# A change to a kernel

A Trainium2 kernel in Tile. Each change is traced through the code before it is run; then its result is given, and at the end why.

## The inputs

From the reference program:

~~~python
D_MODEL = 1024
BATCH = 1
SEQ = 256
DEPTH = 2
PLE_DIM = 256
N_MIXERS = 2
D_FF = 2816
FFN_HALF = 0.5
MLA_HEADS = 16
MLA_Q_RANK = 512
MLA_KV_RANK = 256
MLA_NOPE = 64
MLA_ROPE = 32
MLA_V = 64
ROPE_THETA = 10000.0
FOX_HEADS = 16
FOX_HEAD_DIM = 64
Q_BLOCK = 128
EPS = 1e-6
N_MLA_LAYERS = (DEPTH + N_MIXERS - 1) // N_MIXERS
N_FOX_LAYERS = DEPTH // N_MIXERS
kernel_name = "hybrid_mla_fox_macaron_ple"
_drawn_inputs = setup_inputs
def setup_inputs(seed: int = 0) -> dict:
    key = jax.random.key(seed)
    ks = iter(jax.random.split(key, 40))
    def dense(shape, fan_in):
        return jax.random.normal(next(ks), shape, jnp.float32) * (fan_in ** -0.5)
    def gain(shape):
        return 1.0 + 0.1 * jax.random.normal(next(ks), shape, jnp.float32)
    x = jax.random.normal(next(ks), (BATCH, SEQ, D_MODEL), jnp.float32)
    p = jax.random.normal(next(ks), (DEPTH, BATCH, SEQ, PLE_DIM), jnp.float32)
    positions = jnp.broadcast_to(jnp.arange(SEQ, dtype=jnp.int32), (BATCH, SEQ))
    na, nf = N_MLA_LAYERS, N_FOX_LAYERS
    fox_in = 3 * FOX_HEADS * FOX_HEAD_DIM + FOX_HEADS
    return {
        "x": x,
        "p": p,
        "positions": positions,
        "g_ffn1": gain((DEPTH, D_MODEL)),
        "g_mix": gain((DEPTH, D_MODEL)),
        "g_ffn2": gain((DEPTH, D_MODEL)),
        "g_ple": gain((DEPTH, D_MODEL)),
        "ffn1_w_in": dense((DEPTH, D_MODEL, 2 * D_FF), D_MODEL),
        "ffn1_w_out": dense((DEPTH, D_FF, D_MODEL), D_FF),
        "ffn2_w_in": dense((DEPTH, D_MODEL, 2 * D_FF), D_MODEL),
        "ffn2_w_out": dense((DEPTH, D_FF, D_MODEL), D_FF),
        "ple_w_proj": dense((DEPTH, PLE_DIM, D_MODEL), PLE_DIM),
        "ple_w_gate": dense((DEPTH, D_MODEL, D_MODEL), D_MODEL),
        "mla_w_in": dense((na, D_MODEL, MLA_Q_RANK + MLA_KV_RANK + MLA_ROPE), D_MODEL),
        "mla_g_q_lat": gain((na, MLA_Q_RANK)),
        "mla_w_uq": dense((na, MLA_Q_RANK, MLA_HEADS * (MLA_NOPE + MLA_ROPE)), MLA_Q_RANK),
        "mla_g_kv_lat": gain((na, MLA_KV_RANK)),
        "mla_w_ukv": dense((na, MLA_KV_RANK, MLA_HEADS * (MLA_NOPE + MLA_V)), MLA_KV_RANK),
        "mla_g_qn": gain((na, MLA_NOPE + MLA_ROPE)),
        "mla_g_kn": gain((na, MLA_NOPE + MLA_ROPE)),
        "mla_w_o": dense((na, MLA_HEADS * MLA_V, D_MODEL), MLA_HEADS * MLA_V),
        "fox_w_in": dense((nf, D_MODEL, fox_in), D_MODEL),
        "fox_b_f": jax.random.uniform(next(ks), (nf, FOX_HEADS), jnp.float32, 1.0, 4.0),
        "fox_g_qn": gain((nf, FOX_HEAD_DIM)),
        "fox_g_kn": gain((nf, FOX_HEAD_DIM)),
        "fox_w_o": dense((nf, FOX_HEADS * FOX_HEAD_DIM, D_MODEL), FOX_HEADS * FOX_HEAD_DIM),
    }
def setup_inputs(seed=0):
    import zlib
    import numpy as np
    out = dict(_drawn_inputs(seed))
    spreads = {}
    factors = {'mla_g_q_lat': 3.313,
     'mla_g_qn': 3.42,
     'mla_g_kn': 3.447,
     'fox_g_qn': 3.148,
     'fox_g_kn': 2.779}
    for name, (base, spread) in spreads.items():
        noise = np.random.default_rng([zlib.crc32(name.encode()), seed]).standard_normal(out[name].shape)
        drawn = base * np.exp(spread * noise) if base else spread * noise
        out[name] = __import__('jax').numpy.asarray(drawn.astype(out[name].dtype))
    for name, factor in factors.items():
        out[name] = (out[name] * factor).astype(out[name].dtype)
    return out
~~~

## The kernel

This version passes the check below. Parts that the changes do not touch are left out, as marked.

~~~python
import math
from contextlib import ExitStack
import concourse.bass as bass
import concourse.tile as tile
from concourse import mybir
from concourse._compat import with_exitstack
from concourse.masks import make_identity
F32 = mybir.dt.float32
F32R = mybir.dt.float32r
I32 = mybir.dt.int32
AF = mybir.ActivationFunctionType
ALU = mybir.AluOpType
AX = mybir.AxisListType
P = 128
S = 256
D = 1024
KD = D // P
FF = 2816
KF = FF // P
EPS = 1e-6
NEG = -1e30
HALF = 0.5
HEADS = 16
NOPE = 64
ROPE = 32
QK = NOPE + ROPE
VD = 64
QR = 512
KVR = 256
THETA = 10000.0
FIELDS = 2048
PIECE = 1024
class Weights:
    def __init__(self, nc, raw, split, ahead):
# ... lines 35 to 52 stand in the diff
            hi = self.split.tile([P, PIECE], F32R, name="whi", tag="whi")
# ... lines 54 to 61 stand in the diff
        while self.next_split <= min(u, len(self.units) - 1):
            while self.next_load <= min(self.next_split + 2, len(self.units) - 1):
                self._load(self.next_load)
                self.next_load += 1
            self._split(self.next_split)
            self.next_split += 1
    def get(self):
        u = self.next_use
        self.next_use += 1
        self.prefetch(u + self.ahead)
        pieces = self.tiles.pop(u)
        def block(k):
            for k0, n, h, low in pieces:
                if k0 <= k < k0 + n:
                    return h[:, k - k0, :], low[:, k - k0, :]
        return block
@with_exitstack
def trunk(ctx: ExitStack, tc: tile.TileContext, a: dict, out: bass.AP):
    nc = tc.nc
    PSUM = bass.MemoryType.PSUM
    const = ctx.enter_context(tc.tile_pool(name="const", bufs=1))
    act = ctx.enter_context(tc.tile_pool(name="act", bufs=2))
    stat = ctx.enter_context(tc.tile_pool(name="stat", bufs=2))
    raw = ctx.enter_context(tc.tile_pool(name="raw", bufs=3))
    split = ctx.enter_context(tc.tile_pool(name="split", bufs=6))
    psa = ctx.enter_context(tc.tile_pool(name="psa", bufs=2, space=PSUM))
    psb = ctx.enter_context(tc.tile_pool(name="psb", bufs=4, space=PSUM))
    def pa():
        return psa.tile([P, 1024], F32, name="pa", tag="pa")
    def pb():
        return psb.tile([P, 512], F32, name="pb", tag="pb")
    w = Weights(nc, raw, split, 2)
    def ffn_units(w_in, w_out):
# ... lines 95 to 108 stand in the diff
    FOX_V = 2 * HEADS * 64
    FOX_COLS = 3 * HEADS * 64 + HEADS
# ... lines 111 to 118 stand in the diff
            o_units(a["mla_w_o"][0])
# ... lines 120 to 136 stand in the diff
        nc.tensor.matmul(ps, lhsT=hi, rhs=x[:, k, 1, :], start=False, stop=False, skip_group_check=True)
        nc.tensor.matmul(ps, lhsT=lo, rhs=x[:, k, 0, :], start=False, stop=stop, skip_group_check=True)
    def mm_x(ps, wt, x, k, tt, start, stop):
        t = slice(tt * P, (tt + 1) * P)
# ... lines 141 to 156 stand in the diff
    grope = const.tile([P, 2, ROPE], F32, name="grope")
    nc.scalar.dma_start(grope[:, 0, :], a["mla_g_qn"][0, NOPE:].partition_broadcast(P))
    nc.scalar.dma_start(grope[:, 1, :], a["mla_g_kn"][0, NOPE:].partition_broadcast(P))
    bfb = const.tile([P, HEADS], F32, name="bfb")
    nc.scalar.dma_start(bfb, a["fox_b_f"][0].partition_broadcast(P))
    ident = const.tile([P, P], F32, name="ident")
    make_identity(nc, ident)
    mean_d = const.tile([P, P], F32, name="mean_d")
# ... lines 165 to 172 left out
    mask = const.tile([P, 2 * P], F32, name="mask")
    nc.gpsimd.memset(mask, 0.0)
    nc.gpsimd.affine_select(
        out=mask[:, P:], in_=mask[:, P:], compare_op=ALU.is_ge, fill=NEG, base=0, pattern=[[-1, P]], channel_multiplier=1
    )
# ... lines 178 to 197 stand in the diff
        t = stat.tile([P, n], F32, name=f"rs_t{n}", tag=f"rs_t{n}", bufs=1)
        xh = stat.tile([P, n], F32, name=f"rs_x{n}", tag=f"rs_x{n}", bufs=1)
        nc.vector.tensor_scalar(o.bitcast(I32), x.bitcast(I32), -0.5, 1597463007.0, op0=ALU.mult, op1=ALU.add)
        nc.vector.tensor_scalar(xh, x, -0.5, None, op0=ALU.mult)
        for _ in range(3):
            tt_op(t, o, o, ALU.mult)
            tt_op(t, t, xh, ALU.mult)
            nc.vector.scalar_tensor_tensor(o, t, 1.5, o, op0=ALU.add, op1=ALU.mult)
    h = const.tile([P, KD, S], F32, name="h")
    class Norm:
        def __init__(self, which, layer):
            self.which, self.layer = which, layer
            self.x = act.tile([P, KD, 2, S], F32R, name="xa", tag="xa")
            self.acc = None
        def chunk(self, dp):
            for c in (2 * dp, 2 * dp + 1):
                g = gain(self.which, self.layer, c)
                nc.scalar.activation(self.x[:, c, 0, :], h[:, c, :], AF.Copy, scale=g)
                nc.vector.scalar_tensor_tensor(
                    self.x[:, c, 1, :], h[:, c, :], g, self.x[:, c, 0, :].bitcast(F32), op0=ALU.mult, op1=ALU.subtract
                )
# ... lines 219 to 225 stand in the diff
            tt_op(ss, self.acc[:, 0, :], self.acc[:, 1, :], ALU.add)
            return ss
        def spread(self):
            ss = self.total()
            ms = pb()
            nc.tensor.matmul(ms[:, :S], lhsT=mean_d, rhs=ss, start=True, stop=True)
            x = stat.tile([P, S], F32, name="ms", tag="ms", bufs=1)
            nc.vector.tensor_scalar(x, ms[:, :S], EPS, None, op0=ALU.add)
            r = stat.tile([P, S], F32, name="r", tag="r")
            rsqrt(x, S, r)
            return r
        def by_token(self):
            ss = self.total()
            ms = pb()
            for tt in range(2):
                nc.tensor.matmul(
                    ms[:, tt : tt + 1], lhsT=ss[:, tt * P : (tt + 1) * P], rhs=mean_d[:, 0:1], start=True, stop=True
                )
            x = stat.tile([P, 2], F32, name="mst", tag="mst", bufs=1)
            nc.vector.tensor_scalar(x, ms[:, :2], EPS, None, op0=ALU.add)
            return x
    def two(r):
        return r.unsqueeze(1).broadcast_to([P, 2, S])
    def ffn(norm, after, fpool):
        x = norm.x
        hid = fpool.tile([P, KF, 2, S], F32R, name="hid", tag="hid", bufs=1)
# ... lines 252 to 270 stand in the diff
            hf = fpool.tile([P, 2, S], F32, name="hf", tag="hf")
# ... lines 272 to 293 stand in the diff
            sp = pb()
            nc.tensor.matmul(sp[:, :P], lhsT=qt[:dk, hd, :P], rhs=kt[:dk, hd, :P], start=True, stop=True)
            nc.tensor.matmul(sp[:, P : 3 * P], lhsT=qt[:dk, hd, P:], rhs=kt[:dk, hd, :], start=True, stop=True)
            sm = pool.tile([P, 3 * P], F32, name="sm", tag="sm", bufs=3)
            mx = pool.tile([P, 8], F32, name="mx", tag="mx", bufs=4)
            for tt, (c0, c1) in enumerate(((0, P), (P, 3 * P))):
# ... lines 300 to 308 left out
            for tt, (c0, c1) in enumerate(((0, P), (P, 3 * P))):
                sc = 1.0 if rq is None else rq[:, tt, hd : hd + 1]
# ... lines 311 to 316 left out
            tp = pb()
            for c in range(3):
                nc.tensor.transpose(tp[:, c * P : (c + 1) * P], sm[:, c * P : (c + 1) * P], ident)
            pt = pool.tile([P, 3 * P], F32, name="pt", tag="pt", bufs=4)
# ... lines 321 to 331 left out
        for n in range(2):
            nc.tensor.matmul(
                op[n * 64 : n * 64 + 64, P:S], lhsT=v[:, 1, 2 * j + n, :], rhs=pts[n][:, S:],
                start=False, stop=True, skip_group_check=True,
# ... lines 336 to 357 stand in the diff
        for hd in range(2):
            for tt in range(2):
                nc.tensor.transpose(tp[:dk, hd, tt * P : (tt + 1) * P], src[:, tt, hd, :], ident)
        if scale is None:
            nc.vector.tensor_copy(t[:dk], tp[:dk])
# ... lines 363 to 366 left out
    def rope_tables(pool):
# ... lines 368 to 373 left out
        for tt in range(2):
# ... lines 375 to 379 left out
        def parts(v):
            got = []
# ... lines 382 to 406 left out
        for x, pr, sg in ((a2, p2, 1.0), (a1, p1, 1.0), (kk, pc, -1.0)):
# ... lines 408 to 414 left out
        nc.scalar.activation(sn, hi, AF.Sin, scale=0.5)
# ... lines 416 to 422 left out
        for j in range(2):
            g1 = grope[:, j, :R2].unsqueeze(1).broadcast_to([P, 2, R2])
            g2 = grope[:, j, R2:].unsqueeze(1).broadcast_to([P, 2, R2])
            tt_op(rope_t[:, :, 2 * j, :R2], cs, g1, ALU.mult)
# ... lines 427 to 484 stand in the diff
        skv, rh = rs[:, :2], rs[:, 2:]
        nc.vector.scalar_tensor_tensor(s2, skv, 1.0 / QK, skv, op0=ALU.mult, op1=ALU.mult)
        nc.vector.scalar_tensor_tensor(pe2, rh, 1.0 / QK, rh, op0=ALU.mult, op1=ALU.mult)
# ... lines 488 to 494 stand in the diff
        tt_op(kr, kr, kb, ALU.add)
        tt_op(kr, kr, rh.unsqueeze(2).broadcast_to([P, 2, ROPE]), ALU.mult)
        v = pool.tile([P, 2, HEADS, VD], F32, name="v", tag="v", bufs=1)
# ... lines 498 to 504 stand in the diff
                for k in range(4):
                    mm_x(qp[:, tt, :384], wt(k), zt, k, tt, start=(k == 0), stop=(k == 3))
            wt = w.get()
            kvp = pa().rearrange("p (t c) -> p t c", t=2)
# ... lines 509 to 513 left out
            qn = pool.tile([P, 2, 4, QK], F32, name="qn", tag="qn")
            kn = pool.tile([P, 2, 4, QK], F32, name="kn", tag="kn")
            ms = pool.tile([P, 2, 2, 4], F32, name="msq", tag="msq")
            rk = pool.tile([P, 2, 2, 4], F32, name="rk", tag="rk")
            scr = pool.tile([P, 768], F32, name="scr", tag="scr", bufs=2)
# ... lines 519 to 524 left out
            scr = pool.tile([P, 768], F32, name="scr", tag="scr", bufs=2)
# ... lines 526 to 538 left out
            ks = pool.tile([P, 2, 4], F32, name="ks", tag="ks")
# ... lines 540 to 547 left out
            ra = pool.tile([P, 2, 4, ROPE], F32, name="ra", tag="ra", bufs=1)
            rb = pool.tile([P, 2, 4, ROPE], F32, name="rb", tag="rb", bufs=1)
            tc4 = rope_t[:, :, 0, :].unsqueeze(2).broadcast_to([P, 2, 4, ROPE])
            ts4 = rope_t[:, :, 1, :].unsqueeze(2).broadcast_to([P, 2, 4, ROPE])
            tt_op(ra, qn[:, :, :, NOPE:], tc4, ALU.mult)
# ... lines 553 to 564 stand in the diff
        AUG = HD + 2
        def group(n):
            ps = pa().rearrange("p (t c) -> p t c", t=2)
            for kh in range(2):
                wt = w.get()
                for tt in range(2):
                    for k in range(4):
                        mm_x(ps[:, tt, :n], wt(k), x, kh * 4 + k, tt, start=(kh + k == 0), stop=(kh == 1 and k == 3))
            return ps
        v = pool.tile([P, 2, HEADS, VD], F32, name="v", tag="v", bufs=1)
        o = act.tile([P, KD, 2, S], F32R, name="xa", tag="xa")
        vf = group(272)
        xt = norm.by_token()
        r = pool.tile([P, 2], F32, name="fr", tag="fr", bufs=1)
# ... lines 579 to 584 stand in the diff
                    v[:, tt, h0 : h0 + n, :], ps[:, tt, : n * VD].rearrange("p (h c) -> p h c", h=n), AF.Copy, scale=r[:, tt : tt + 1]
                )
        def tmp(name):
            return pool.tile([P, 2, HEADS], F32, name=name, tag=name, bufs=1)
        fl, t, s, q, m, cum, ncum = (tmp(f"f{j}") for j in range(7))
        for tt in range(2):
# ... lines 591 to 595 left out
        nc.scalar.activation(t, t, AF.Tanh, scale=0.5)
# ... lines 597 to 607 left out
        cp = pb()
        nc.tensor.matmul(cp[:, :HEADS], lhsT=upper, rhs=m[:, 0, :], start=True, stop=True)
        nc.tensor.matmul(cp[:, HEADS : 2 * HEADS], lhsT=ones, rhs=m[:, 0, :], start=True, stop=False)
        nc.tensor.matmul(cp[:, HEADS : 2 * HEADS], lhsT=upper, rhs=m[:, 1, :], start=False, stop=True)
# ... lines 612 to 653 stand in the diff
            nc.scalar.dma_start(pn[:, tt, :], a["p"][i, 0, tt * P : (tt + 1) * P, :])
        pt = act.tile([P, 2, 2, S], F32R, name="pt_in", tag="pt_in", bufs=1)
        tp = pb().rearrange("p (k t) -> p k t", k=2)
        for k in range(2):
            for tt in range(2):
                nc.tensor.transpose(tp[:, k, tt * P : (tt + 1) * P], pn[:, tt, k * P : (k + 1) * P], ident)
# ... lines 660 to 662 left out
    def ple(norm, pt, after, pool):
        x = norm.x
        wt = w.get()
        pr = []
        for q in range(2):
            ps = pa().rearrange("p (b t) -> p b t", b=4)
            for b in range(4):
                for k in range(2):
                    c = (4 * q + b) * P
                    mm_w(ps[:, b, :], wt(k), slice(c, c + P), pt, k, start=(b % 2 == 0 and k == 0), stop=(k == 1))
            pr.append(ps)
        r = None
        for dp in range(4):
            wt = w.get()
            gp = pb().rearrange("p (b t) -> p b t", b=2)
            for kh in range(2):
                for b in range(2):
                    for k in range(kh * 4, kh * 4 + 4):
                        mm_w(gp[:, b, :], wt(k), slice(b * P, (b + 1) * P), x, k, start=(k == 0 and b == 0), stop=(k == KD - 1))
            if r is None:
                r = norm.spread()
            gt = pool.tile([P, 2, S], F32, name="gt", tag="gt")
            tt_op(gt, gp, two(r), ALU.mult)
            nc.scalar.activation(gt, gt, AF.Sigmoid)
# ... lines 687 to 701 stand in the diff
        for c in range(2):
            for tt in range(2):
                nc.tensor.transpose(
                    tp[:, c, tt * P : (tt + 1) * P], xn[:, tt, (2 * dp + c) * P : (2 * dp + c + 1) * P], ident
# ... lines 706 to 711 stand in the diff
            ffn(norm, nxt, pool)
            if i == 0:
                rope_tables(pool)
        norm = nxt
        with tc.tile_pool(name=f"mix_{i}", bufs=2, reuse_waits="tile") as pool:
            lazy = Lazy(Norm, 2, i)
            (mla if i == 0 else fox)(norm, lazy, pool)
            norm = lazy.norm
        pt = p_parts(i)
        nxt = Norm(3, i)
# ... lines 722 to 730 stand in the diff
    def chunk(self, dp):
        if self.norm is None:
            n, which, layer = self.make
            self.norm = n(which, layer)
        self.norm.chunk(dp)
# ... lines 736 to 759 left out
~~~

## The check

Each version is built for the chip and then run in the instruction-level simulator with its race detector on. The run must end, and the outputs must be finite and agree with the reference within bounds. A version can fail by a data race, a semaphore race, a deadlock, NaN or inf, wrong values, a read of memory that it has not written, or a refusal by the build. The simulator fills memory that was never written with NaN and refuses most reads of bytes that still belong to an earlier tile. Tile gives a tile its slot at its first write; tiles of one tag take their slots in the order in which the code first writes them, while other ready work may be reordered; a deadlock over slots is found when the kernel is built. The race detector takes semaphore waits and drains, with what follows from them, as order. Queue order serves between TensorE's matmuls and transposes, except in the row-tile case below; on another engine it does not order a compute instruction's write after an earlier compute instruction's read, whatever the distance. It also counts as data races, when nothing orders them, two engines on one PSUM bank and 32-partition quadrant, reads included; two matmuls from different row tiles of one tiling mode into one bank and quadrant; and two Pool instructions in which different Q7 cores both read or both write the same 16 partitions, the cores being counted from each operand's start partition. A wait on an engine's compute instruction covers its earlier compute instructions. Most reads of SBUF or PSUM bytes last written under another tensor's name are refused, padding included.

## Change 1, to the kernel above

~~~diff
--- before.py
+++ after.py
@@ -35,18 +35,25 @@
         self.nc, self.raw, self.split, self.ahead = nc, raw, split, ahead
         self.units, self.tiles, self.next_load, self.next_split, self.next_use = [], {}, 0, 0, 0
         self.loaded = {}
-    def add(self, src, piece_axis=None):
+    def add(self, *src):
         self.units.append(src)
     def _load(self, u):
-        src = self.units[u]
-        k, c = src.shape[0] // P, src.shape[1]
+        k, c = self.units[u][0].shape[0] // P, sum(src.shape[1] for src in self.units[u])
         raw = self.raw.tile([P, FIELDS], F32, name="raw", tag="raw")
         view = raw[:, : k * c].rearrange("p (k c) -> p k c", k=k)
-        self.nc.sync.dma_start(view, src.rearrange("(k p) c -> p k c", p=P))
+        step = k if u else 2
+        for k0 in range(0, k, step):
+            c0 = 0
+            for src in self.units[u]:
+                c1 = c0 + src.shape[1]
+                rows = src[k0 * P : (k0 + step) * P, :]
+                self.nc.sync.dma_start(view[:, k0 : k0 + step, c0:c1], rows.rearrange("(k p) c -> p k c", p=P))
+                c0 = c1
         self.loaded[u] = (view, k, c)
     def _split(self, u):
         view, k, c = self.loaded.pop(u)
         per = max(1, PIECE // c) if k * c > PIECE else k
+        step = per if u else 2
         pieces = []
         for k0 in range(0, k, per):
             n = min(per, k - k0)
@@ -54,8 +61,11 @@
             lo = self.split.tile([P, PIECE], F32R, name="wlo", tag="wlo")
             h = hi[:, : n * c].rearrange("p (k c) -> p k c", k=n)
             low = lo[:, : n * c].rearrange("p (k c) -> p k c", k=n)
-            self.nc.scalar.copy(h, view[:, k0 : k0 + n, :])
-            self.nc.vector.tensor_tensor(low, view[:, k0 : k0 + n, :], h.bitcast(F32), op=ALU.subtract)
+            for j in range(0, n, step):
+                part = slice(j, min(j + step, n))
+                whole = view[:, k0 + part.start : k0 + part.stop, :]
+                self.nc.scalar.copy(h[:, part, :], whole)
+                self.nc.vector.tensor_tensor(low[:, part, :], whole, h[:, part, :].bitcast(F32), op=ALU.subtract)
             pieces.append((k0, n, h, low))
         self.tiles[u] = pieces
     def prefetch(self, u):
@@ -95,14 +105,14 @@
         for f in range(KF // 2):
             w.add(w_in[:, f * 256 : (f + 1) * 256])
             w.add(w_in[:, FF + f * 256 : FF + (f + 1) * 256])
+        for dp in range(4):
+            for k0 in range(0, KF, 8):
+                w.add(w_out[k0 * P : min(k0 + 8, KF) * P, dp * 256 : (dp + 1) * 256])
+    def o_units(w_o):
         for half in range(2):
-            for k0 in range(0, KF, 4):
-                n = min(4, KF - k0)
-                w.add(w_out[k0 * P : (k0 + n) * P, half * 512 : (half + 1) * 512])
-    def o_units(w_o):
-        for kh in range(2):
-            for half in range(2):
-                w.add(w_o[kh * 512 : (kh + 1) * 512, half * 512 : (half + 1) * 512])
+            w.add(w_o[:512, half * 512 : (half + 1) * 512])
+        for k in (4, 6):
+            w.add(w_o[k * P : (k + 2) * P, :])
     def halves(m, c0, c1):
         for kh in range(2):
             w.add(m[kh * 512 : (kh + 1) * 512, c0:c1])
@@ -111,8 +121,10 @@
     for i in range(2):
         ffn_units(a["ffn1_w_in"][i], a["ffn1_w_out"][i])
         if i == 0:
-            halves(a["mla_w_in"][0], 0, QR)
-            halves(a["mla_w_in"][0], QR, QR + KVR + ROPE)
+            mw = a["mla_w_in"][0]
+            for c in range(3):
+                w.add(mw[:, c * 256 : (c + 1) * 256])
+            w.add(mw[:, QR + KVR :], mw[:, : P - ROPE])
             for g in range(4):
                 w.add(a["mla_w_uq"][0][:, g * 384 : (g + 1) * 384])
                 w.add(a["mla_w_ukv"][0][:, g * 512 : (g + 1) * 512])
@@ -120,17 +132,22 @@
         else:
             fw = a["fox_w_in"][0]
             halves(fw, FOX_V + 768, FOX_COLS)
-            for g in range(2):
-                halves(fw, g * 512, (g + 1) * 512)
-                halves(fw, 1024 + g * 512, 1024 + (g + 1) * 512)
-                if g == 0:
-                    halves(fw, FOX_V, FOX_V + 384)
-                    halves(fw, FOX_V + 384, FOX_V + 768)
+            for g in range(4):
+                w.add(fw[:, g * 256 : (g + 1) * 256])
+                w.add(fw[:, 1024 + g * 256 : 1024 + (g + 1) * 256])
+                if g < 2:
+                    halves(fw, FOX_V + g * 384, FOX_V + (g + 1) * 384)
             o_units(a["fox_w_o"][0])
         ffn_units(a["ffn2_w_in"][i], a["ffn2_w_out"][i])
         w.add(a["ple_w_proj"][i])
-        for g in range(4):
-            w.add(a["ple_w_gate"][i][:, g * 256 : (g + 1) * 256])
+        pg = a["ple_w_gate"][i]
+        if i == 0:
+            for g in range(4):
+                w.add(pg[:, g * 256 : (g + 1) * 256])
+        else:
+            for kh in range(2):
+                for half in range(2):
+                    w.add(pg[kh * 512 : (kh + 1) * 512, half * 512 : (half + 1) * 512])
     def mm_w(ps, wt, cols, x, k, start, stop):
         hi, lo = wt[0][:, cols], wt[1][:, cols]
         nc.tensor.matmul(ps, lhsT=hi, rhs=x[:, k, 0, :], start=start, stop=False, skip_group_check=True)
@@ -141,16 +158,21 @@
         nc.tensor.matmul(ps, lhsT=x[:, k, 0, t], rhs=wt[0], start=start, stop=False, skip_group_check=True)
         nc.tensor.matmul(ps, lhsT=x[:, k, 0, t], rhs=wt[1], start=False, stop=False, skip_group_check=True)
         nc.tensor.matmul(ps, lhsT=x[:, k, 1, t], rhs=wt[0], start=False, stop=stop, skip_group_check=True)
+    grow1 = const.tile([16, P], F32, name="grow1")
+    nc.scalar.dma_start(grow1, a["g_ffn1"].rearrange("l (k p) -> (l k) p", p=P))
     xn = raw.tile([P, FIELDS], F32, name="raw", tag="raw").rearrange("p (t d) -> p t d", t=2)
-    for tt in range(2):
-        nc.scalar.dma_start(xn[:, tt, :], a["x"][0, tt * P : (tt + 1) * P, :])
-    grow = const.tile([68, P], F32, name="grow")
+    for dp in range(4):
+        c = slice(dp * 256, (dp + 1) * 256)
+        nc.scalar.dma_start(xn[:, :, c], a["x"][0, :, c].rearrange("(t p) c -> p t c", p=P))
+    w.prefetch(0)
+    grow = const.tile([58, P], F32, name="grow")
     nc.vector.memset(grow, 0.0)
-    for t, name in enumerate(("g_ffn1", "g_mix", "g_ffn2", "g_ple")):
+    for t, name in enumerate(("g_mix", "g_ffn2", "g_ple")):
         nc.scalar.dma_start(grow[t * 16 : (t + 1) * 16, :], a[name].rearrange("l (k p) -> (l k) p", p=P))
     for t, name in enumerate(("mla_g_qn", "mla_g_kn", "fox_g_qn", "fox_g_kn")):
-        nc.scalar.dma_start(grow[64 + t : 65 + t, : a[name].shape[1]], a[name])
-    w.prefetch(0)
+        nc.scalar.dma_start(grow[48 + t : 49 + t, : a[name].shape[1]], a[name])
+    nc.scalar.dma_start(grow[52:56, :], a["mla_g_q_lat"].rearrange("l (k p) -> (l k) p", p=P))
+    nc.scalar.dma_start(grow[56:58, :], a["mla_g_kv_lat"].rearrange("l (k p) -> (l k) p", p=P))
     pos_i = const.tile([P, 2], I32, name="pos_i")
     for tt in range(2):
         nc.scalar.dma_start(pos_i[:, tt : tt + 1], a["positions"][0, tt * P : (tt + 1) * P].unsqueeze(1))
@@ -178,20 +200,15 @@
     invf = const.tile([P, ROPE // 2], F32, name="invf")
     for j in range(ROPE // 2):
         nc.gpsimd.memset(invf[:, j : j + 1], float(THETA ** (-2.0 * j / ROPE)))
-    gvec = const.tile([P, 68], F32, name="gvec")
-    gps = pb()
-    nc.tensor.transpose(gps[:, :68], grow, ident[:68, :68])
-    nc.vector.tensor_copy(gvec, gps[:, :68])
+    gvec = const.tile([P, 74], F32, name="gvec")
+    def gains(rows, n, c):
+        gps = pb()
+        nc.tensor.transpose(gps[:, :n], rows, ident[:n, :n])
+        nc.vector.tensor_copy(gvec[:, c : c + n], gps[:, :n])
+    gains(grow1, 16, 0)
     def gain(which, layer, k):
         j = which * 16 + layer * 8 + k
         return gvec[:, j : j + 1]
-    qsc = const.tile([P, 2], F32, name="qsc")
-    nc.vector.memset(qsc[:, 0:1], QK**-0.5)
-    nc.vector.memset(qsc[:, 1:2], 1.0)
-    for j, (c, sc) in enumerate(((64, QK**-0.5), (66, VD**-0.5))):
-        nc.vector.scalar_tensor_tensor(
-            qsc[:NOPE, j : j + 1], gvec[:NOPE, c : c + 1], sc, gvec[:NOPE, c + 1 : c + 2], op0=ALU.mult, op1=ALU.mult
-        )
     def tt_op(o, x, y, op):
         nc.vector.tensor_tensor(o, x, y, op=op)
     def rsqrt(x, n, o):
@@ -219,7 +236,7 @@
             sq = stat.tile([P, 2, S], F32, name="sq", tag="sq")
             nc.scalar.activation(sq, h[:, 2 * dp : 2 * dp + 2, :], AF.Square)
             if self.acc is not None:
-                tt_op(sq, sq, self.acc, ALU.add)
+                nc.gpsimd.tensor_tensor(sq, sq, self.acc, op=ALU.add)
             self.acc = sq
         def total(self):
             ss = stat.tile([P, S], F32, name="ss", tag="ss", bufs=1)
@@ -252,19 +269,24 @@
         r = rh = None
         for f in range(KF // 2):
             ps = pa().rearrange("p (u b t) -> p u b t", u=2, b=2)
-            for u in range(2):
-                wt = w.get()
-                for kh in range(2):
+            def part(u, wt, ks):
+                for k in ks:
                     for b in range(2):
-                        for k in range(kh * 4, kh * 4 + 4):
-                            mm_w(
-                                ps[:, u, b, :], wt(k), slice(b * P, (b + 1) * P), x, k,
-                                start=(k == 0 and b == 0), stop=(k == KD - 1),
-                            )
-                if r is None:
-                    r = norm.spread()
-                    rh = stat.tile([P, S], F32, name="rh", tag="rh")
-                    nc.vector.tensor_scalar(rh, r, HALF, None, op0=ALU.mult)
+                        mm_w(
+                            ps[:, u, b, :], wt(k), slice(b * P, (b + 1) * P), x, k,
+                            start=(k == 0 and b == 0), stop=(k == KD - 1),
+                        )
+            if f == 0:
+                wg, wu = w.get(), w.get()
+                for ks in (range(6), range(6, KD)):
+                    part(0, wg, ks)
+                    part(1, wu, ks)
+                r = norm.spread()
+                rh = stat.tile([P, S], F32, name="rh", tag="rh")
+                nc.vector.tensor_scalar(rh, r, HALF, None, op0=ALU.mult)
+            else:
+                for u in range(2):
+                    part(u, w.get(), range(KD))
             gt = fpool.tile([P, 2, S], F32, name="gt", tag="gt")
             tt_op(gt, ps[:, 0], two(r), ALU.mult)
             nc.scalar.activation(gt, gt, AF.Silu)
@@ -272,22 +294,21 @@
             tt_op(hf, gt, ps[:, 1], ALU.mult)
             nc.scalar.copy(hid[:, 2 * f : 2 * f + 2, 0, :], hf)
             tt_op(hid[:, 2 * f : 2 * f + 2, 1, :], hf, hid[:, 2 * f : 2 * f + 2, 0, :].bitcast(F32), ALU.subtract)
-        for half in range(2):
-            ps = pa().rearrange("p (b t) -> p b t", b=4)
-            for k0 in range(0, KF, 4):
+        for dp in range(4):
+            ps = pb().rearrange("p (b t) -> p b t", b=2)
+            for k0 in range(0, KF, 8):
                 wt = w.get()
-                for k in range(min(4, KF - k0)):
-                    for b in range(4):
+                for k in range(min(8, KF - k0)):
+                    for b in range(2):
                         mm_w(
                             ps[:, b, :], wt(k), slice(b * P, (b + 1) * P), hid, k0 + k,
-                            start=(k0 + k == 0 and b % 2 == 0), stop=(k0 + k == KF - 1),
+                            start=(k0 + k == 0 and b == 0), stop=(k0 + k == KF - 1),
                         )
-            for dp in range(2):
-                ot = fpool.tile([P, 2, S], F32, name="ot", tag="ot")
-                tt_op(ot, ps[:, 2 * dp : 2 * dp + 2, :], two(rh), ALU.mult)
-                c = slice(half * 4 + 2 * dp, half * 4 + 2 * dp + 2)
-                tt_op(h[:, c, :], h[:, c, :], ot, ALU.add)
-                after.chunk(half * 2 + dp)
+            ot = fpool.tile([P, 2, S], F32, name="ot", tag="ot")
+            tt_op(ot, ps, two(rh), ALU.mult)
+            c = slice(2 * dp, 2 * dp + 2)
+            tt_op(h[:, c, :], h[:, c, :], ot, ALU.add)
+            after.chunk(dp)
     def attend(pool, qt, kt, dk, v, rq, o, j):
         pts = []
         for hd in range(2):
@@ -336,22 +357,34 @@
             )
         nc.scalar.copy(o[:, j, 0, :], op[:, :S])
         tt_op(o[:, j, 1, :], op[:, :S], o[:, j, 0, :].bitcast(F32), ALU.subtract)
-    def out_proj(o, after):
-        ps = [pa().rearrange("p (b t) -> p b t", b=4) for _ in range(2)]
-        for kh in range(2):
+    class OutProj:
+        def __init__(self, o, after):
+            self.o, self.after = o, after
+            self.ps = [pa().rearrange("p (b t) -> p b t", b=4) for _ in range(2)]
+        def mm(self, wt, k, j, cols):
+            mm_w(
+                self.ps[j // 4][:, j % 4, :], wt, slice(cols, cols + P), self.o, k, start=(k == 0 and j % 2 == 0), stop=(k == KD - 1)
+            )
+        def first(self):
             for half in range(2):
                 wt = w.get()
                 for k in range(4):
                     for b in range(4):
-                        mm_w(
-                            ps[half][:, b, :], wt(k), slice(b * P, (b + 1) * P), o, kh * 4 + k,
-                            start=(kh == 0 and k == 0 and b % 2 == 0), stop=(kh == 1 and k == 3),
-                        )
-                if kh == 1:
-                    for dp in range(2):
-                        c = slice(half * 4 + 2 * dp, half * 4 + 2 * dp + 2)
-                        tt_op(h[:, c, :], h[:, c, :], ps[half][:, 2 * dp : 2 * dp + 2, :], ALU.add)
-                        after.chunk(half * 2 + dp)
+                        self.mm(wt(k), k, half * 4 + b, b * P)
+        def rest(self):
+            wt = w.get()
+            for k in range(2):
+                for j in range(KD):
+                    self.mm(wt(k), 4 + k, j, j * P)
+            wt = w.get()
+            for dp in range(4):
+                for k in range(2):
+                    for j in (2 * dp, 2 * dp + 1):
+                        self.mm(wt(k), 6 + k, j, j * P)
+                c = slice(2 * dp, 2 * dp + 2)
+                b = 2 * (dp % 2)
+                tt_op(h[:, c, :], h[:, c, :], self.ps[dp // 2][:, b : b + 2, :], ALU.add)
+                self.after.chunk(dp)
     def heads_t(pool, src, dk, name, scale):
         t = pool.tile([P, 2, S], F32, name=name, tag=name)
         tp = pb().rearrange("p (h t) -> p h t", h=2)
@@ -427,58 +460,76 @@
             tt_op(rope_t[:, :, 2 * j, R2:], cs, g2, ALU.mult)
             nc.vector.scalar_tensor_tensor(rope_t[:, :, 2 * j + 1, :R2], sn, -1.0, g2, op0=ALU.mult, op1=ALU.mult)
             tt_op(rope_t[:, :, 2 * j + 1, R2:], sn, g1, ALU.mult)
+    def mixed(dense, attn, o, after):
+        got = {0: dense(0)}
+        for g in range(4):
+            if g < 3:
+                got[g + 1] = dense(g + 1)
+            else:
+                proj = OutProj(o, after)
+                proj.first()
+            attn(g, *got.pop(g))
+        proj.rest()
     def mla(norm, after, pool):
         x = norm.x
         R2 = ROPE // 2
-        glat = pool.tile([P, QR + KVR], F32, name="glat", tag="glat", bufs=1)
-        nc.gpsimd.dma_start(glat[:, :QR], a["mla_g_q_lat"][0].partition_broadcast(P))
-        nc.gpsimd.dma_start(glat[:, QR:], a["mla_g_kv_lat"][0].partition_broadcast(P))
-        za = pa().rearrange("p (t c) -> p t c", t=2)
-        zb = pa().rearrange("p (t c) -> p t c", t=2)
-        for ps, n in ((za, QR), (zb, KVR + ROPE)):
-            for kh in range(2):
-                wt = w.get()
-                for tt in range(2):
-                    for k in range(4):
-                        mm_x(ps[:, tt, :n], wt(k), x, kh * 4 + k, tt, start=(kh + k == 0), stop=(kh == 1 and k == 3))
+        zps = [pa().rearrange("p (b t) -> p b t", b=4) for _ in range(2)]
+        zt = pool.tile([P, 6, 2, S], F32R, name="zt", tag="zt", bufs=1)
+        kpet = pool.tile([ROPE, S], F32, name="kpet", tag="kpet", bufs=1)
+        def zmm(c, wt, ks):
+            for k in ks:
+                for b in range(2 if c < 3 else 1):
+                    mm_w(
+                        zps[c // 2][:, 2 * (c % 2) + b, :], wt(k), slice(b * P, (b + 1) * P), x, k,
+                        start=(k == 0 and b == 0), stop=(k == KD - 1),
+                    )
+        wa, wb = w.get(), w.get()
+        for ks in (range(6), range(6, KD)):
+            zmm(0, wa, ks)
+            zmm(1, wb, ks)
+        zmm(2, w.get(), range(KD))
+        zmm(3, w.get(), range(KD))
+        sq = []
+        for c in range(3):
+            zc = zps[c // 2][:, 2 * (c % 2) : 2 * (c % 2) + 2, :]
+            for b in range(2):
+                g = gvec[:, 68 + 2 * c + b : 69 + 2 * c + b]
+                nc.scalar.activation(zt[:, 2 * c + b, 0, :], zc[:, b, :], AF.Copy, scale=g)
+                nc.vector.scalar_tensor_tensor(
+                    zt[:, 2 * c + b, 1, :], zc[:, b, :], g, zt[:, 2 * c + b, 0, :].bitcast(F32), op0=ALU.mult, op1=ALU.subtract
+                )
+            zq = pool.tile([P, 2, S], F32, name="zq", tag="zq", bufs=3)
+            nc.scalar.activation(zq, zc, AF.Square)
+            sq.append(zq)
+        nc.scalar.copy(kpet, zps[1][:ROPE, 2, :])
+        nc.gpsimd.tensor_tensor(sq[0], sq[0], sq[1], op=ALU.add)
+        for zq in (sq[0], sq[2]):
+            nc.gpsimd.tensor_tensor(zq[:, 0, :], zq[:, 0, :], zq[:, 1, :], op=ALU.add)
         xt = norm.by_token()
-        zg = pool.tile([P, 2, QR + KVR], F32, name="zg", tag="zg", bufs=1)
+        sp = pb()
+        for j, zq in enumerate((sq[0], sq[2])):
+            for tt in range(2):
+                nc.tensor.matmul(
+                    sp[:, 2 * j + tt : 2 * j + tt + 1], lhsT=zq[:, 0, tt * P : (tt + 1) * P], rhs=mean_d[:, :1], start=True, stop=True
+                )
+        for tt in range(2):
+            nc.tensor.transpose(
+                sp[:, 64 + tt * ROPE : 64 + (tt + 1) * ROPE], kpet[:, tt * P : (tt + 1) * P], ident[:ROPE, :ROPE]
+            )
+        sums = pool.tile([P, 3, 2], F32, name="sums", tag="sums", bufs=1)
+        nc.vector.tensor_copy(sums[:, :2, :], sp[:, :4].rearrange("p (j t) -> p j t", j=2))
         kpe = pool.tile([P, 2, ROPE], F32, name="kpe", tag="kpe", bufs=1)
-        sums = pool.tile([P, 3, 2], F32, name="sums", tag="sums", bufs=1)
-        zt = pool.tile([P, 6, 2, S], F32R, name="zt", tag="zt", bufs=1)
-        for tt in range(2):
-            tt_op(zg[:, tt, :QR], za[:, tt, :], glat[:, :QR], ALU.mult)
-            scr = pool.tile([P, 768], F32, name="scr", tag="scr", bufs=2)
-            nc.scalar.activation(scr[:, :QR], za[:, tt, :], AF.Square, accum_out=sums[:, 0, tt : tt + 1])
-            tp = pb()
-            for c in range(4):
-                nc.tensor.transpose(tp[:, c * P : (c + 1) * P], zg[:, tt, c * P : (c + 1) * P], ident)
-            tpv = tp.rearrange("p (c t) -> p c t", c=4)
-            t = slice(tt * P, (tt + 1) * P)
-            nc.scalar.copy(zt[:, :4, 0, t], tpv)
-            tt_op(zt[:, :4, 1, t], tpv, zt[:, :4, 0, t].bitcast(F32), ALU.subtract)
-        for tt in range(2):
-            tt_op(zg[:, tt, QR:], zb[:, tt, :KVR], glat[:, QR:], ALU.mult)
-            scr = pool.tile([P, 768], F32, name="scr", tag="scr", bufs=2)
-            nc.scalar.activation(scr[:, :KVR], zb[:, tt, :KVR], AF.Square, accum_out=sums[:, 1, tt : tt + 1])
-            nc.scalar.activation(
-                scr[:, KVR : KVR + ROPE], zb[:, tt, KVR : KVR + ROPE], AF.Square, accum_out=sums[:, 2, tt : tt + 1]
-            )
-            nc.vector.tensor_copy(kpe[:, tt, :], zb[:, tt, KVR : KVR + ROPE])
-            tp = pb()
-            for c in range(2):
-                nc.tensor.transpose(tp[:, c * P : (c + 1) * P], zg[:, tt, QR + c * P : QR + (c + 1) * P], ident)
-            tpv = tp.rearrange("p (c t) -> p c t", c=4)[:, :2]
-            t = slice(tt * P, (tt + 1) * P)
-            nc.scalar.copy(zt[:, 4:, 0, t], tpv)
-            tt_op(zt[:, 4:, 1, t], tpv, zt[:, 4:, 0, t].bitcast(F32), ALU.subtract)
+        nc.vector.tensor_copy(kpe, sp[:, 64 : 64 + 2 * ROPE].rearrange("p (t c) -> p t c", t=2))
+        kb = pool.tile([P, 2, ROPE], F32, name="kb", tag="kb", bufs=1)
+        tt_op(kb, kpe, kpe, ALU.mult)
+        nc.vector.tensor_reduce(sums[:, 2, :], kb, axis=AX.X, op=ALU.add)
         small = pool.tile([P, 16], F32, name="small", tag="small", bufs=1)
         ex, yq, yk, rr, e2, pe2, s2 = (small[:, 2 * j : 2 * j + 2] for j in range(7))
         nc.vector.tensor_scalar(ex, xt, EPS, None, op0=ALU.mult)
-        nc.vector.scalar_tensor_tensor(yq, sums[:, 0, :], 1.0 / QR, ex, op0=ALU.mult, op1=ALU.add)
+        nc.vector.scalar_tensor_tensor(yq, sums[:, 0, :], D / QR, ex, op0=ALU.mult, op1=ALU.add)
         nc.vector.tensor_scalar(yq, yq, EPS, None, op0=ALU.mult)
         yr = pool.tile([P, 4], F32, name="yr", tag="yr", bufs=1)
-        nc.vector.scalar_tensor_tensor(yr[:, :2], sums[:, 1, :], 1.0 / KVR, ex, op0=ALU.mult, op1=ALU.add)
+        nc.vector.scalar_tensor_tensor(yr[:, :2], sums[:, 1, :], D / KVR, ex, op0=ALU.mult, op1=ALU.add)
         nc.vector.tensor_copy(yr[:, 2:], xt)
         rs = pool.tile([P, 4], F32, name="rs", tag="rs", bufs=1)
         rsqrt(yr, 4, rs)
@@ -488,7 +539,6 @@
         tt_op(pe2, pe2, sums[:, 2, :], ALU.mult)
         nc.vector.tensor_scalar(pe2, pe2, EPS, None, op0=ALU.add)
         kr = pool.tile([P, 2, ROPE], F32, name="kr", tag="kr", bufs=1)
-        kb = pool.tile([P, 2, ROPE], F32, name="kb", tag="kb", bufs=1)
         tt_op(kr, kpe, rope_t[:, :, 2, :], ALU.mult)
         tt_op(kb[:, :, :R2], kpe[:, :, R2:], rope_t[:, :, 3, :R2], ALU.mult)
         tt_op(kb[:, :, R2:], kpe[:, :, :R2], rope_t[:, :, 3, R2:], ALU.mult)
@@ -498,7 +548,7 @@
         o = act.tile([P, KD, 2, S], F32R, name="xa", tag="xa")
         def by_head(t):
             return t.unsqueeze(2).broadcast_to([P, 2, 4])
-        for g in range(4):
+        def dense(g):
             wt = w.get()
             qp = pa().rearrange("p (t c) -> p t c", t=2)
             for tt in range(2):
@@ -553,12 +603,14 @@
             tt_op(rb[:, :, :, :R2], qn[:, :, :, NOPE + R2 :], ts4[:, :, :, :R2], ALU.mult)
             tt_op(rb[:, :, :, R2:], qn[:, :, :, NOPE : NOPE + R2], ts4[:, :, :, R2:], ALU.mult)
             tt_op(qn[:, :, :, NOPE:], ra, rb, ALU.add)
+            return qn, kn, rk
+        def attn(g, qn, kn, rk):
             for j in range(2):
                 hs = slice(2 * j, 2 * j + 2)
                 qt = heads_t(pool, qn[:, :, hs, :], QK, "qt", qsc[:QK, 0:1])
                 kt = heads_t(pool, kn[:, :, hs, :], QK, "kt", None)
                 attend(pool, qt, kt, QK, v, rk[:, 0, :, hs], o, 2 * g + j)
-        out_proj(o, after)
+        mixed(dense, attn, o, after)
     def fox(norm, after, pool):
         x = norm.x
         HD = 64
@@ -579,6 +631,9 @@
         rsqrt(xt, 2, r)
         ex = pool.tile([P, 2], F32, name="fex", tag="fex", bufs=1)
         nc.vector.tensor_scalar(ex, xt, EPS, None, op0=ALU.mult)
+        exb = pool.tile([P, 2, 2, 4], F32, name="fexb", tag="fexb", bufs=1)
+        for u in range(2):
+            nc.vector.tensor_copy(exb[:, u], ex.unsqueeze(2).broadcast_to([P, 2, 4]))
         def values(ps, h0, n):
             for tt in range(2):
                 nc.scalar.activation(
@@ -612,42 +667,47 @@
         cpv = cp[:, : 2 * HEADS].rearrange("p (t h) -> p t h", t=2)
         nc.vector.tensor_copy(cum, cpv)
         nc.vector.tensor_scalar(ncum, cpv, -1.0, None, op0=ALU.mult)
-        def normed(ps, g, name, extra):
-            scr = pool.tile([P, 1024], F32, name="scr", tag="scr", bufs=2)
-            nc.scalar.activation(scr.rearrange("p (t c) -> p t c", t=2), ps, AF.Square)
-            ms = pool.tile([P, 2, 8], F32, name="fms", tag="fms")
-            rk = pool.tile([P, 2, 8], F32, name="frk", tag="frk")
-            nc.vector.tensor_reduce(
-                ms.rearrange("p t h -> p (t h)"), scr.rearrange("p (h c) -> p h c", c=HD), axis=AX.X, op=ALU.add
-            )
-            nc.vector.scalar_tensor_tensor(
-                ms, ms, 1.0 / HD, ex.unsqueeze(2).broadcast_to([P, 2, 8]), op0=ALU.mult, op1=ALU.add
-            )
-            rsqrt(ms.rearrange("p t h -> p (t h)"), 16, rk.rearrange("p t h -> p (t h)"))
-            t8 = pool.tile([P, 2, 8, AUG], F32, name=name, tag=name)
-            tt_op(
-                t8[:, :, :, :HD], ps.rearrange("p t (h c) -> p t h c", h=8),
-                rk.unsqueeze(3).broadcast_to([P, 2, 8, HD]), ALU.mult,
-            )
-            for c, src in enumerate(extra):
-                dst = t8[:, :, :, HD + c]
-                if src is None:
-                    nc.gpsimd.memset(dst, 1.0)
-                else:
-                    nc.vector.tensor_copy(dst, src[:, :, 8 * g : 8 * g + 8])
-            return t8
-        for g in range(2):
-            qa = normed(group(512), g, "qa", (cum, None))
-            ka = normed(group(512), g, "ka", (None, ncum))
-            if g == 0:
-                values(group(384), 0, 6)
-                values(group(384), 6, 6)
-            for j in range(4):
+        def dense(g):
+            ps = pa().rearrange("p (u t c) -> p u t c", u=2, t=2)
+            for u in range(2):
+                wt = w.get()
+                for k in range(KD):
+                    for tt in range(2):
+                        mm_x(ps[:, u, tt, :], wt(k), x, k, tt, start=(k == 0 and tt == 0), stop=(k == KD - 1))
+            ms = pool.tile([P, 2, 2, 4], F32, name="fms", tag="fms")
+            rk = pool.tile([P, 2, 2, 4], F32, name="frk", tag="frk")
+            for u in range(2):
+                scr = pool.tile([P, 512], F32, name="scr", tag="scr", bufs=2)
+                nc.scalar.activation(scr.rearrange("p (t c) -> p t c", t=2), ps[:, u], AF.Square)
+                nc.vector.tensor_reduce(
+                    ms[:, u].rearrange("p t h -> p (t h)"), scr.rearrange("p (h c) -> p h c", c=HD), axis=AX.X, op=ALU.add
+                )
+            nc.vector.scalar_tensor_tensor(ms, ms, 1.0 / HD, exb, op0=ALU.mult, op1=ALU.add)
+            rsqrt(ms.rearrange("p u t h -> p (u t h)"), 16, rk.rearrange("p u t h -> p (u t h)"))
+            got = []
+            for u, extra in enumerate(((cum, None), (None, ncum))):
+                t4 = pool.tile([P, 2, 4, AUG], F32, name="qk"[u] + "a", tag="qk"[u] + "a")
+                tt_op(
+                    t4[:, :, :, :HD], ps[:, u].rearrange("p t (h c) -> p t h c", h=4),
+                    rk[:, u].unsqueeze(3).broadcast_to([P, 2, 4, HD]), ALU.mult,
+                )
+                for c, src in enumerate(extra):
+                    dst = t4[:, :, :, HD + c]
+                    if src is None:
+                        nc.gpsimd.memset(dst, 1.0)
+                    else:
+                        nc.gpsimd.tensor_copy(dst, src[:, :, 4 * g : 4 * g + 4])
+                got.append(t4)
+            if g < 2:
+                values(group(384), 6 * g, 6)
+            return got
+        def attn(g, qa, ka):
+            for j in range(2):
                 hs = slice(2 * j, 2 * j + 2)
                 qt = heads_t(pool, qa[:, :, hs, :], AUG, "qt", qsc[:AUG, 1:2])
                 kt = heads_t(pool, ka[:, :, hs, :], AUG, "kt", None)
-                attend(pool, qt, kt, AUG, v, None, o, 4 * g + j)
-        out_proj(o, after)
+                attend(pool, qt, kt, AUG, v, None, o, 2 * g + j)
+        mixed(dense, attn, o, after)
     def p_parts(i):
         pn = act.tile([P, 2, 256], F32, name="on", tag="on")
         for tt in range(2):
@@ -687,15 +747,47 @@
             tt_op(gt, gt, pr[dp // 2][:, 2 * (dp % 2) : 2 * (dp % 2) + 2, :], ALU.mult)
             tt_op(h[:, 2 * dp : 2 * dp + 2, :], h[:, 2 * dp : 2 * dp + 2, :], gt, ALU.add)
             after.chunk(dp)
-    class Result:
-        def chunk(self, dp):
-            tp = pb().rearrange("p (t c) -> p t c", t=2)
-            for tt in range(2):
-                for c in range(2):
-                    nc.tensor.transpose(tp[:, tt, c * P : (c + 1) * P], h[:, 2 * dp + c, tt * P : (tt + 1) * P], ident)
-            on = act.tile([P, 2, 256], F32, name="on", tag="on")
-            nc.vector.tensor_copy(on, tp)
-            nc.sync.dma_start(out[0].rearrange("(t p) d -> p t d", p=P)[:, :, dp * 256 : (dp + 1) * 256], on)
+    def ple_last(norm, pt, pool):
+        x = norm.x
+        wt = w.get()
+        both = act.tile([P, 2, 2, D], F32, name="xa", tag="xa")
+        pr, hn = both[:, 0], both[:, 1]
+        for half in range(2):
+            c = slice(half * 512, (half + 1) * 512)
+            for tt in range(2):
+                ps = pb()
+                for k in range(2):
+                    mm_x(ps, (wt(k)[0][:, c], wt(k)[1][:, c]), pt, k, tt, start=(k == 0), stop=(k == 1))
+                nc.scalar.copy(pr[:, tt, c], ps)
+        gp = [pa().rearrange("p (t c) -> p t c", t=2) for _ in range(2)]
+        for kh in range(2):
+            for half in range(2):
+                wt = w.get()
+                c = slice(half * 512, (half + 1) * 512)
+                for tt in range(2):
+                    for k in range(4):
+                        mm_x(gp[half][:, tt, :], wt(k), x, kh * 4 + k, tt, start=(kh + k == 0), stop=(kh == 1 and k == 3))
+                if kh == 0:
+                    continue
+                if half == 0:
+                    xt = norm.by_token()
+                    r = pool.tile([P, 2], F32, name="pr_r", tag="pr_r", bufs=1)
+                    rsqrt(xt, 2, r)
+                    for q in range(2):
+                        for tt in range(2):
+                            tp = pb()
+                            for b in range(4):
+                                nc.tensor.transpose(tp[:, b * P : (b + 1) * P], h[:, 4 * q + b, tt * P : (tt + 1) * P], ident)
+                            nc.vector.tensor_copy(hn[:, tt, q * 512 : (q + 1) * 512], tp)
+                for tt in range(2):
+                    for q in range(2):
+                        cq = slice(q * 256, (q + 1) * 256)
+                        co = slice(half * 512 + q * 256, half * 512 + q * 256 + 256)
+                        gt = pool.tile([P, 256], F32, name="gn", tag="gn", bufs=4)
+                        nc.scalar.activation(gt, gp[half][:, tt, cq], AF.Sigmoid, scale=r[:, tt : tt + 1])
+                        tt_op(gt, gt, pr[:, tt, co], ALU.mult)
+                        tt_op(gt, gt, hn[:, tt, co], ALU.add)
+                        nc.sync.dma_start(out[0, tt * P : (tt + 1) * P, co], gt)
     norm = Norm(0, 0)
     for dp in range(4):
         tp = pb().rearrange("p (c t) -> p c t", c=2)
@@ -706,6 +798,14 @@
                 )
         nc.vector.tensor_copy(h[:, 2 * dp : 2 * dp + 2, :], tp)
         norm.chunk(dp)
+    gains(grow, 58, 16)
+    qsc = const.tile([P, 2], F32, name="qsc")
+    nc.vector.memset(qsc[:, 0:1], QK**-0.5)
+    nc.vector.memset(qsc[:, 1:2], 1.0)
+    for j, (c, sc) in enumerate(((64, QK**-0.5), (66, VD**-0.5))):
+        nc.vector.scalar_tensor_tensor(
+            qsc[:NOPE, j : j + 1], gvec[:NOPE, c : c + 1], sc, gvec[:NOPE, c + 1 : c + 2], op0=ALU.mult, op1=ALU.mult
+        )
     for i in range(2):
         nxt = Norm(1, i)
         with tc.tile_pool(name=f"ffn1_{i}", bufs=2, reuse_waits="tile") as pool:
@@ -722,9 +822,12 @@
         with tc.tile_pool(name=f"ffn2_{i}", bufs=2, reuse_waits="tile") as pool:
             ffn(norm, nxt, pool)
             norm = nxt
-            lazy = Lazy(Norm, 0, 1) if i == 0 else Result()
-            ple(norm, pt, lazy, pool)
-            norm = lazy.norm if i == 0 else None
+            if i == 0:
+                lazy = Lazy(Norm, 0, 1)
+                ple(norm, pt, lazy, pool)
+                norm = lazy.norm
+            else:
+                ple_last(norm, pt, pool)
 class Lazy:
     def __init__(self, norm, which, layer):
         self.make, self.norm = (norm, which, layer), None
~~~

### Trace

1. The diff, in order.
   - `Weights`: `add(*src)`; `_load` joins sources; unit 0 loads and splits in steps of 2 (tags raw, whi, wlo).
   - Units: new order and shapes for w_out, w_o, mla_w_in, fox_w_in and the last ple gate.
   - Setup: `grow1`, `grow` of 58 rows, `gvec` of 74 columns, `qsc` moved after the first norm, x loaded by column quarters.
   - `Norm.chunk`: the sum of squares moves to Pool.
   - `ffn`: two units held at f=0; the output uses one `pb` bank per dp.
   - `OutProj` and `mixed`: dense(g+1) is issued ahead of attn(g).
   - `mla`: latents are computed feature-major; `zq`, `kpet`, `sp` are new; `glat` and `zg` go.
   - `fox`: groups of 4 heads, `exb`, Pool copies.
   - `ple_last` replaces `Result`.

2. Loads. Unit 0 is [1024,256]: k=8, c=256, step 2. k0=0,2,4,6 fills all 2048 fields. Other units take `step = k`, one DMA per source. The joined unit has 32+96=128 columns; c0 goes 0, 32, 128, and 8·128=1024 fits one piece. In the split of unit 0, per=4, so parts 0:2 and 2:4 cover n=4. Elsewhere `step = per` gives one part. For w_out the last unit has k=6, pieces of 4 and 2. A [256,1024] unit gives per=1, two pieces. All sizes fit.

3. Unit order against `w.get()`. ffn consumes gate, up (11 times), then 4×3 w_out units: matches. mla: three units of 256, the joined one, then uq and ukv per dense, then o. fox: group(272) takes 2, each dense takes q and k, then two halves for g<2: matches. `first` takes the two halves of rows 0..511, `rest` takes k=4..5 and k=6..7. In the last ple the unit order kh, half is the loop order. Closed.

4. Can holding two units deadlock? At `wg, wu = w.get(), w.get()` the second call splits unit u+3. Units u, u+1, u+2 hold six pieces, and whi and wlo have six slots each, so u+3 waits for matmuls on `wg`. Those need `wg`, `wu` and norm.x only, all written earlier, and nothing of u+3. The same holds for `wa, wb`. Raw slots: xn holds one of three, and unit 2 may wait for its transposes, which need ident and a pb slot but no weight. No cycle is found.

5. Gains. `gains(grow1, 16, 0)` writes columns 0..15, which `gain(0, 0, c)` reads. `gains(grow, 58, 16)` puts g_mix at 16..31, g_ffn2 at 32..47 and g_ple at 48..63, as `which * 16` needs. Rows 48..51 become 64..67 for qsc, 52..55 become 68..71, 56..57 become 72..73. zt reads 68+2c+b, last 73. The memset covers the short rows, so no NaN reaches the transpose. qsc is assigned before any mixer runs.

6. Norm on Pool. `sq` and `acc` are SBUF tiles from partition 0, so each Q7 core keeps its own 16 partitions; no PSUM operand is involved. Two sq slots hold the new and old sums, and the next chunk waits for the older one. `total` reads acc before the following norm writes sq, in each stage including `ple_last`.

7. ffn banks. ps[:, u] is 512 fp32, one bank. At k=0, b=0 starts and clears the bank's bits; b=1 finds them clear and overwrites. k=3 accumulates; k=7 stops. Splitting k into 0..5 and 6..7 interleaves two different banks, so neither start clears the other's sum. This agrees with the Trainium skill's PSUM page on first_mm clearing a whole bank. The output for dp is one bank, start only at k0+k=0, b=0, stop at 21; h chunks 2dp and 2dp+1 match columns dp·256.

8. mla banks. c=0,1,2 use banks 0,1 of zps[0] and bank 0 of zps[1]; c=3 uses index 2, the second bank of zps[1], with b=0 only. Index 3 stays unwritten: is it read? zc spans 2(c%2)..+2 for c<3, so only indices 0..1 of zps[1]; kpet reads `zps[1][:ROPE, 2, :]`, rows 0..31, which are columns 768..799. Not read. The other 96 rows are filler.

9. mla sums. Pool adds sq[1] into sq[0], then folds the two halves of sq[0] and sq[2]. The matmul with mean_d (1/D, as by_token uses it) gives sum/1024; D/QR=2 and D/KVR=4 restore the means over 512 and 256. `sums[:, 2, :]` is the raw sum of kpe², as the old accumulator gave. In sp, each start clears only bits, and columns 0..3 and 64..127 are disjoint, so data survives. Do the K=32 transposes raise a row-tile conflict? Both take rows 0..31, the same tile; the K=128 matmuls use the whole array, another mode. The stated race rule concerns different row tiles of one mode, so it is not met. kb is written by the square, reduced, then rewritten on Vector; Tile tracks that pair. zt is z·g per feature in place of the transposed product; the values are the same.

10. `mixed`. dense(0), dense(1), attn(0): qn, kn and rk have two slots, two live. dense(2) needs slot 0, free after attn(0), which needs nothing of dense(2). At g=3 OutProj takes both pa slots after dense(3) is evacuated, and attn uses pb only. `first` reads o chunks 0..3, written by attn(0) and attn(1). `rest` reads 4..7 after attn(3). Starts at even j, k=0 clear banks j//2; odd j follows in the same k. k=7 stops before the h add. The xa slots: Norm(1).x is dead before Norm(2).x is first written in `rest`, since all dense calls precede it.

11. fox. scr is 512=8·64, index (t h), matching ms[:, u]. exb is ex over 4 heads for each u, fully written before use. rk[:, u] scales [P,2,4,64]. Columns 64 and 65 get cum and 1, or 1 and ncum, slice 4g..4g+4, last 12..15. Pool and Vector write disjoint bytes. Values: heads 12..15 first, 0..5 with dense(0), 6..11 with dense(1). attn(0) runs after both, attn(3) uses 12..15. Output chunk 2g+j pairs heads 4g+2j and the next.

12. `ple_last`. `both` is 4·1024 fp32 = 16 KiB, equal to xa, and takes the slot of Norm(2).x, dead after ffn2. pr is written for tt=0,1 and both halves; hn for q=0,1 and both tt, before the first gated product. The gate accumulates kh=0,1 over its own bank per (half, tt). Sigmoid(scale·gp) with r per token equals the old product. h is final after ffn2, and rows tt·128, columns co cover 1024 for each token. gt has four slots and each waits for its DMA. Scalar and Vector reads of PSUM are of finished tiles, whose order Tile makes.

13. Space. mla drops 3072+6144 bytes and adds 6144+1024; fox shrinks. ffn2 gains 4 KiB of gn plus a little over hid 44 KiB and three 4 KiB tags; const, act, stat, raw and split make about 138.5 KiB, so about 199 KiB against about 208 usable. Closed.

14. Weighing. No fault was met. The riskiest new accesses are the second held unit, closed by matmuls that need `wg`, `wu` and norm.x and nothing of u+3, and sp's mixed matmuls and transposes in one bank, closed by their disjoint columns and `start=True, stop=True` on each matmul. Left-out lines in dense keep a small doubt. The forecast is a pass.

Verdict before the run: it passes the check (chance of passing: 85 in 100).

### Result

The version passed the check.

## Why change 1 passed

A near version was refused by the build:

~~~text
AssertionError: scalar_tensor_tensor: in1 lowers to [[2, 128], [0, 2], [1, 2], [0, 4]], which has 3 free dimensions of more than one element; the compiler back end takes at most two besides the partition dimension (contiguous dimensions merge: slice or rearrange the operand so that they do, or issue one scalar_tensor_tensor per outer index) (the compiler back end: "ScalarTensorTensor instruction requires 2D or 3D inputs")
  line 816, in trunk: (mla if i == 0 else fox)(norm, lazy, pool)
  line 708, in fox: mixed(dense, attn, o, after)
  line 464, in mixed: got = {0: dense(0)}
  line 683, in dense: nc.vector.scalar_tensor_tensor(ms, ms, 1.0 / HD, exb, op0=ALU.mult, op1=ALU.add)
~~~

From that version to this one:

~~~diff
--- before.py
+++ after.py
@@ -632,4 +632,7 @@
         ex = pool.tile([P, 2], F32, name="fex", tag="fex", bufs=1)
         nc.vector.tensor_scalar(ex, xt, EPS, None, op0=ALU.mult)
+        exb = pool.tile([P, 2, 2, 4], F32, name="fexb", tag="fexb", bufs=1)
+        for u in range(2):
+            nc.vector.tensor_copy(exb[:, u], ex.unsqueeze(2).broadcast_to([P, 2, 4]))
         def values(ps, h0, n):
             for tt in range(2):
@@ -680,5 +683,4 @@
                     ms[:, u].rearrange("p t h -> p (t h)"), scr.rearrange("p (h c) -> p h c", c=HD), axis=AX.X, op=ALU.add
                 )
-            exb = ex.unsqueeze(1).unsqueeze(3).broadcast_to([P, 2, 2, 4])
             nc.vector.scalar_tensor_tensor(ms, ms, 1.0 / HD, exb, op0=ALU.mult, op1=ALU.add)
             rsqrt(ms.rearrange("p u t h -> p (u t h)"), 16, rk.rearrange("p u t h -> p (u t h)"))
@@ -749,6 +751,6 @@
         x = norm.x
         wt = w.get()
-        pr = pool.tile([P, 2, D], F32, name="pr", tag="pr", bufs=1)
-        hn = pool.tile([P, 2, D], F32, name="hn", tag="hn", bufs=1)
+        both = act.tile([P, 2, 2, D], F32, name="xa", tag="xa")
+        pr, hn = both[:, 0], both[:, 1]
         for half in range(2):
             c = slice(half * 512, (half + 1) * 512)
~~~

The easiest place to break was the `ex` term in fox's `dense`. The new statistics tile `ms` is `[P, 2, 2, 4]` (q/k, token tile, head), while `ex` is only `[P, 2]`. The near version passed the view `ex.unsqueeze(1).unsqueeze(3).broadcast_to([P, 2, 2, 4])` as `in1` of `scalar_tensor_tensor`. The message prints it as `[[2, 128], [0, 2], [1, 2], [0, 4]]`. The steps 0, 1, 0 do not merge, so three free dimensions of more than one element remain. The rule that decides is in the message: at most two besides the partition dimension.

This version gives `exb` its own tile, fills it once with `nc.vector.tensor_copy(exb[:, u], ex.unsqueeze(2).broadcast_to([P, 2, 4]))` for u = 0 and 1, and passes the tile. Its 2·2·4 = 16 elements are contiguous and merge into one dimension, as those of `ms` do. Each copy's source has two free dimensions. Both copies are written before `mixed` calls `dense(0)`, and `ex` does not change afterwards, so one fill serves all four groups. The printed diff also moves `pr` and `hn` of `ple_last` from `pool` into the `xa` slot of `act`; the message does not concern them, since the build stopped in fox's `dense`, which comes before `ple_last`. The kernel before the change used `ex.unsqueeze(2).broadcast_to([P, 2, 8])` in the same instruction: two free dimensions, because q and k were normalised separately.

On a chip. No chip run of this version is shown, and a pass in the simulator leaves that open.

The trace in hindsight. The forecast was right. Step 11 touched the deciding operand, with "exb is ex over 4 heads for each u, fully written before use". That settles the values and the first write, but it never counts the free dimensions of `in1`, and step 14 does not name `exb` among the risks. The use of `mean_d` as 1/D in step 9 leans on a left-out definition, and step 14 admits a doubt over left-out `dense` lines. The pass settles both for the simulator. It also shows that the tiles fit and that no slot deadlock arises, as steps 13 and 4 argued, but it does not confirm step 13's figure of about 199 KiB.

To carry over. When a change merges two `scalar_tensor_tensor` calls into one over a wider tile, write out each broadcast operand's steps and counts, merge what is contiguous, and check that at most two free dimensions remain; otherwise materialise the operand in a tile first.
